# Transformer layers with mixed attention and gated feed-forward networks in float32

A Trainium2 kernel in Tile, and a series of changes to it. Each change is traced through the code, then its result is given.

The kernel emits instructions for 256 tokens, held as two halves of 128, while the Python class `Order` keeps a modelled clock that decides which pending generator emits next. The weights listed in `stream` are loaded by DMA into `raws` tiles; ScalarE copies each unit to a float32r high part and VectorE subtracts to get the low part, and TensorE forms each product with such a unit from three matmuls over high and low parts. Rings such as `banks`, `slots` and `pairs` hand fixed tiles from one user to the next, and `Mark` objects hold back the emission of a reader until its producer has been emitted. Each feed-forward network runs 11 steps of 256 hidden columns, keeping the four output sums in four PSUM banks. `pin` fixes the order of the instructions given to it on each engine, and the framework derives the semaphores from the order in which accesses to each tile are emitted.

## The inputs

The reference program's inputs, by name, type and shape:

~~~text
x: float32 [1, 256, 1024]
norm_mix_pre: float32 [1, 1024]
norm_mix_post: float32 [1, 1024]
w_in: float32 [1, 1024, 5128]
b_f: float32 [1, 8]
conv_w: float32 [1, 3, 512]
w_branch: float32 [1, 2, 512, 1024]
w_out: float32 [1, 1024, 1024]
norm_ffn_pre: float32 [1, 1024]
norm_ffn_post: float32 [1, 1024]
w_gate_up: float32 [1, 1024, 5632]
w_down: float32 [1, 2816, 1024]
c_2: float32 [1, 1024]
rel_bias_2: float32 [32, 8]
ada_w_2: float32 [2, 1024, 6144]
ada_b_2: float32 [2, 6144]
norm_g_2: float32 [2, 4, 1024]
moba_w_qkv_2: float32 [1, 1024, 3072]
moba_w_o_2: float32 [1, 1024, 1024]
diff_w_qkv_2: float32 [1, 1024, 3072]
diff_w_o_2: float32 [1, 1024, 1024]
diff_lambda_2: float32 [1, 4, 64]
diff_subln_g_2: float32 [1, 128]
ffn_w_in_2: float32 [2, 1024, 5632]
ffn_w_out_2: float32 [2, 2816, 1024]
~~~

## The kernel

This version passes the check below. Parts that the changes do not touch are left out, as marked.

~~~python
import heapq
import math
from contextlib import ExitStack
import numpy as np
import concourse.bass as bass
import concourse.tile as tile
from concourse import mybir
from concourse._compat import with_exitstack
from concourse.masks import make_identity
F32 = mybir.dt.float32
F32R = mybir.dt.float32r
AF = mybir.ActivationFunctionType
OP = mybir.AluOpType
AX = mybir.AxisListType
PSUM = bass.MemoryType.PSUM
DRAM = bass.MemoryType.DRAM
P = 128
D = 1024
NKT = D // P
HID = 2816
STEPS = HID // 256
EPS = 1e-6
NEG = -1e30
LAMBDA_INIT = 0.8 - 0.6 * math.exp(-0.3 * 1)
START = 3.0
SLACK = 0.5
ENOUGH = 4
STOCK = 9
ADA_START, ADA_EARLY, ADA_LATE = 30.0, 5.5, 8.0
HEADS_1, HEADS_2 = 9.0, 2.0
LAG = 3
class Mark:
    def __init__(self, t=None):
        self.t = t
class Gain:
    def __init__(self):
        self.tile, self.load = None, Mark()
        self.marks = [self.load]
class Ring:
    def __init__(self, tiles):
        self.free = [[0.0, t] for t in tiles]
    def when(self):
        return min((t for t, _ in self.free), default=None)
    def take(self):
        one = min(self.free, key=lambda r: r[0])
        self.free.remove(one)
        return one[1]
    def give(self, one, t):
        self.free.append([t, one])
class Lane:
    def __init__(self, order, eng, fixed, per):
        self.order, self.eng, self.fixed, self.per = order, eng, fixed, per
        self.free, self.last, self.table = 0.0, None, None
    def __getattr__(self, name):
        fn = getattr(self.eng, name)
        def call(out, *args, after=0.0, **kw):
            self.order.pin(self, fn(out, *args, **kw))
            n = math.prod((args[0] if name == "reduce_sum" else out).shape[1:])
            aps = sum(hasattr(v, "shape") for v in (*args[1:], kw.get("scale"), kw.get("bias"), kw.get("accum_out")))
            cost = self.fixed + self.per * n
            src = args[0] if args and hasattr(args[0], "tensor") else None
            if src is not None and src.tensor.name.startswith("bank"):
                cost -= 0.042 if name == "activation" else 0.0
            elif name == "tensor_scalar":
# ... lines 65 to 67 left out
            elif name in ("tensor_scalar", "scalar_tensor_tensor"):
                cost += 0.06 * (aps - (name[0] == "s"))
            if name == "activation" and args[1] not in (AF.Copy, AF.Square, AF.Identity, AF.Abs) and args[1] != self.table:
                self.table = args[1]
                cost += 1.3
            start = max(self.free, after, self.order.now)
            self.free = start + cost
            return self.free + 0.15
        return call
class Order:
    def __init__(self, tc):
        nc = tc.nc
        self.tc, self.nc, self.now, self.seq = tc, nc, 0.0, 0
        self.tasks, self.dma_free, self.urgent = [], 0.0, 0
        self.fill = lambda force=False: None
        self.pe = Lane(self, nc.tensor, 0, 0)
        self.A = Lane(self, nc.scalar, 0.093, 1 / 1200)
        self.V = Lane(self, nc.vector, 0.065, 1 / 960)
        self.G = Lane(self, nc.gpsimd, 0.46, 0)
        self.S = Lane(self, nc.sync, 0, 0)
    def pin(self, lane, one):
        if lane.last is not None:
            self.tc.add_manual_dep(one.ins, lane.last.name,
                                   mybir.DependencyInfo(mybir.DependencyClass.NoSync, mybir.DependencyReason.DATA),
                                   reason="program order")
        lane.last = one.ins
    def dma(self, out, src, lane=None):
        lane = lane or self.S
        self.pin(lane, lane.eng.dma_start(out, src))
        self.dma_free = max(self.dma_free, self.now + 1.2) + 4 * math.prod(out.shape) / 360e3
        return self.dma_free + 1.1
    def mm(self, out, lhsT, rhs, start, stop, shared=False):
        self.pin(self.pe, self.nc.tensor.matmul(out, lhsT, rhs, start=start, stop=stop, skip_group_check=shared))
        n = math.prod(out.shape[1:])
        self.now += n / 2400 * (1 if rhs.dtype == F32R else 4)
        return self.now + 0.2
    def tr(self, out, src, ident):
        self.pin(self.pe, self.nc.tensor.transpose(out, src, ident))
        self.now += 0.107
        return self.now + 0.2
    def spawn(self, gen, at=0.0):
        self.seq += 1
        heapq.heappush(self.tasks, (max(at, self.now), self.seq, gen))
    def pump(self):
        while self.tasks and self.tasks[0][0] <= self.now:
            _, seq, gen = heapq.heappop(self.tasks)
            t = next(gen, None)
            if t is not None:
                heapq.heappush(self.tasks, (max(t, self.now + 0.01), seq, gen))
        self.fill()
    def idle(self, to):
        while self.now < to:
            self.now = min(to, self.now + 0.1)
            self.pump()
    def wait(self, mark):
        t0 = self.now
        while mark.t is None:
            self.idle(self.now + 0.1)
            assert self.now < t0 + 300, "nothing sets the mark"
        self.idle(mark.t)
    def hold(self, ring):
        while ring.when() is None:
            self.idle(self.now + 0.1)
        self.idle(ring.when())
        return ring.take()
    def until(self, *marks):
        for m in marks:
            while m.t is None or m.t > self.now:
                yield self.now + 0.1 if m.t is None else m.t
    def get(self, ring):
        while ring.when() is None or ring.when() > self.now:
            yield self.now + 0.1 if ring.when() is None else ring.when()
        return ring.take()
class Unit:
    def __init__(self, raw, at, w, where):
        self.raw, self.at, self.w, self.where = raw, at, w, where
        self.slot, self.ready, self.uses, self.fresh = None, None, 2, True
class Raw:
    def __init__(self, ap, nk, w, where):
        self.ap, self.nk, self.w = ap, nk, w
        per = max(1, w // 512)
        cw = w // per
        self.units = [Unit(self, i * cw, cw, where) for i in range(nk * per)]
        self.tile, self.arrival, self.left = None, None, nk * per
@with_exitstack
def block_kernel(ctx: ExitStack, tc: tile.TileContext, a: dict, onehot: bass.AP, out: bass.AP):
    nc = tc.nc
    o = Order(tc)
    A, V, G = o.A, o.V, o.G
    ps_out = out.rearrange("b s d -> (b s) d")
    cst = ctx.enter_context(tc.tile_pool(name="cst", bufs=1))
    psum = ctx.enter_context(tc.tile_pool(name="psum", bufs=1, space=PSUM))
    dram = ctx.enter_context(tc.tile_pool(name="dram", bufs=1, space=DRAM))
    def ring(pool, name, n, shape, dtype=F32):
        return Ring([pool.tile(shape, dtype, name=f"{name}{i}") for i in range(n)])
    def small(name, shape, dtype=F32):
        return cst.tile(shape, dtype, name=name)
    banks = ring(psum, "bank", 8, [P, 512])
    raws = ring(cst, "raw", 3, [P, 2048])
    araws = ring(cst, "araw", 2, [P, 1024])
    slots = Ring([(small(f"hi{i}", [P, 512], F32R), small(f"lo{i}", [P, 512], F32R)) for i in range(16)])
    st = ring(cst, "st", 4, [P, 528])
    ch = ring(cst, "ch", 3, [P, 512])
    ep = ring(cst, "ep", 4, [P, 384])
    gains = ring(cst, "gain", 2, [P, D])
    asum = ring(cst, "asum", 2, [P, 512])
# ... lines 174 to 176 left out
    def tiny_tile():
        tiny_at[0] += 1
        return tiny[tiny_at[0] % len(tiny)]
    pairs = ring(cst, "pair", 4, [P, 4, 256], F32R)
    x = [small(f"x{h}", [P, D]) for h in range(2)]
    hT = (small("hTh", [P, NKT, 256], F32R), small("hTl", [P, NKT, 256], F32R))
    stream = []
    def cols(w, c0, n, where, kt=NKT):
        v = w.rearrange("(k p) c -> p k c", p=P)
        for k0 in range(0, kt, 4):
            stream.append(Raw(v[:, k0:k0 + 4, c0:c0 + n], 4, n, where))
    def square(w, where):
        v = w.rearrange("(k p) c -> p k c", p=P)
        for k0 in (0, 4):
            for n in range(2):
                stream.append(Raw(v[:, k0:k0 + 4, n * 512:(n + 1) * 512], 4, 512, where))
    def ffn_stream(w_gu, w_dn, where):
        gu = w_gu.rearrange("(k p) (g c) -> p k g c", p=P, g=2)
        dn = w_dn.rearrange("(k p) c -> p k c", p=P)
        def up(s):
            for k0 in (0, 4):
                stream.append(Raw(gu[:, k0:k0 + 4, :, s * 256:(s + 1) * 256], 4, 512, where))
        def down(s):
            stream.append(Raw(dn[:, 2 * s:2 * s + 2, :], 2, 1024, where))
        up(0)
        up(1)
        down(0)
        for s in range(2, STEPS - 1):
            up(s)
            if s - 1 < STEPS - LAG:
                down(s - 1)
        up(STEPS - 1)
        for s in range(STEPS - LAG, STEPS):
            down(s)
# ... lines 211 to 219 left out
    ffn_stream(a["w_gate_up"][0], a["w_down"][0], 1)
    for l, nm in enumerate(("moba", "diff")):
        qkv = a[f"{nm}_w_qkv_2"][0]
        for c0 in (0, D, 512, D + 512, 2 * D, 2 * D + 512):
# ... lines 224 to 226 left out
    units = [u for r in stream for u in r.units]
    pos = dict(raw=0, unit=0, lo=0, use=0, scope=None, first=0)
    more = Ring([])
    def issue_raw():
        r = stream[pos["raw"]]
        pos["raw"] += 1
        r.tile = raws.take()
        if len(r.ap.shape) == 4:
            dst = r.tile.rearrange("p (k g c) -> p k g c", g=2, c=r.w // 2)
            for g in range(2):
                r.arrival = o.dma(dst[:, :, g], r.ap[:, :, g])
        else:
            r.arrival = o.dma(r.tile[:, :r.nk * r.w].rearrange("p (k c) -> p k c", c=r.w), r.ap)
    def fill(force=False):
        slack = SLACK if not o.urgent or pos["lo"] - pos["first"] < ENOUGH else 0.0
        while True:
            while pos["raw"] < len(stream) and raws.when() is not None and raws.when() <= o.now:
                issue_raw()
            some = False
            if pos["unit"] < len(units) and pos["unit"] - pos["lo"] < 3:
                u = units[pos["unit"]]
                pool = more if u.where and more.when() is not None and more.when() <= o.now else slots
                come = u.raw.arrival is not None and u.raw.arrival <= o.now
                place = pool.when() is not None and pool.when() <= o.now
                if come and place and (force or A.free <= o.now + slack):
                    some = True
                    pos["unit"] += 1
                    u.pool, u.slot = pool, pool.take()
                    u.hi, u.lo = (t[:, :u.w] for t in u.slot)
                    u.hi_ready = A.activation(u.hi, u.raw.tile[:, u.at:u.at + u.w], AF.Copy)
            if pos["lo"] < pos["unit"]:
                u = units[pos["lo"]]
                if force or max(V.free, u.hi_ready) <= o.now + slack:
                    some = True
                    pos["lo"] += 1
                    u.ready = V.tensor_sub(u.lo, u.raw.tile[:, u.at:u.at + u.w], u.hi.bitcast(F32), after=u.hi_ready)
                    u.raw.left -= 1
                    if not u.raw.left:
                        raws.give(u.raw.tile, u.ready)
            force = False
            if not some:
                return
    def split(hi, lo, src, after=0.0):
        t = A.activation(hi, src, AF.Copy, after=after)
        return V.tensor_sub(lo, src, hi.bitcast(F32), after=t)
    def take(n):
        got = [u for r in stream[pos["use"]:pos["use"] + n] for u in r.units]
        pos["use"] += n
        return got
    def use(u):
        t0 = o.now
        while u.ready is None:
            fill(True)
            if u.ready is None:
                o.idle(o.now + 0.1)
            assert o.now < t0 + 300, "no place for the next weights"
        o.idle(u.ready)
        if u.fresh:
            pos["first"] += 1
        u.fresh = False
        u.uses -= 1
        return u.hi, u.lo
    def triple(ps, xh, xl, u, start=False, stop=False):
        wh, wl = use(u)
        o.mm(ps, xh, wh, start, False)
        o.pump()
        o.mm(ps, xh, wl, False, False)
        o.pump()
        t = o.mm(ps, xl, wh, False, stop)
        if not u.uses:
            u.pool.give(u.slot, t)
        o.pump()
        return t
    def product(ps, pair, h, ks, us, marks=None, first=True, last=True):
        n = len(us)
        for i, (k, u) in enumerate(zip(ks, us)):
            if marks is not None:
                o.wait(marks[h][k // 4])
            c = slice(h * P, (h + 1) * P)
            t = triple(ps, pair[0][:, k, c], pair[1][:, k, c], u, first and i == 0, last and i == n - 1)
        return t
    def turned_product(us, blocks, marks):
        for k, u in enumerate(us):
            for h in range(2):
                o.wait(marks[h][k // 4])
            u.uses = 1
            wh, wl = use(u)
            xh, xl = hT[0][:, k], hT[1][:, k]
            last = k == len(us) - 1
            for ps, cs in blocks:
                for i, c in enumerate(cs):
                    out, w = ps[:, i * 256:(i + 1) * 256], slice(c, c + P)
                    o.mm(out, wh[:, w], xh, k == 0 and i == 0, False, True)
                    o.pump()
                    o.mm(out, wh[:, w], xl, False, False, True)
                    o.pump()
                    t = o.mm(out, wl[:, w], xh, False, last and i == len(cs) - 1, True)
                    o.pump()
            u.pool.give(u.slot, t)
        return t
    allk = range(NKT)
    def marks2():
        return [[Mark(), Mark()] for _ in range(2)]
    def group(us, w, task, marks, hs=(0, 1)):
        for h in hs:
            ps = o.hold(banks)
            t = product(ps[:, :w], hT, h, allk, us, marks)
            o.spawn(task(h, ps), t)
    x_in = [[Mark(), Mark()] for _ in range(2)]
    xin = a["x"].rearrange("b (h p) d -> h p (b d)", p=P)
    vec = {}
    def rows(*wanted, lane=None):
        n = sum(k for _, _, k in wanted)
        got, e, r = small(f"cols{n}", [P, n]), o.hold(ep), 0
        t = e[:n, :P]
        for name, ap, k in wanted:
            arrival = o.dma(t[r:r + k, :], ap, lane)
            vec[name] = got[:, r:r + k]
            r += k
        return got, e, arrival
    def turn_rows(got, e, arrival, mark):
        yield arrival
        n = got.shape[1]
        t = e[:n, :P]
        tp = yield from o.get(banks)
        r = o.tr(tp[:, :n], t, ident[:n, :n])
        ep.give(e, r)
        yield r
        mark.t = V.tensor_copy(got, tp[:, :n])
        banks.give(tp, mark.t)
    def load_x(h):
        for n in range(2):
            c = slice(n * 512, (n + 1) * 512)
            x_in[h][n].t = o.dma(x[h][:, c], xin[h][:, c])
    load_x(0)
# ... lines 362 to 376 left out
    o.now = START
    def rstd(dst, parts, n=1, pair=True):
        t = tiny_tile()
        if pair:
            r = V.scalar_tensor_tensor(t[:, :1], parts[:, 0:1], EPS, parts[:, 1:2], op0=OP.add, op1=OP.add)
        else:
            r = V.tensor_scalar(t[:, :n], parts, EPS, None, op0=OP.add)
        yield r
        yield G.tensor_tensor(dst, t[:, :n], mhalf.to_broadcast([P, n]), op=OP.pow)
    def squares(srcs, marks):
        parts = tiny_tile()
        for i, s in enumerate(srcs):
            yield from o.until(marks[i])
            t = A.activation(junk, s, AF.Square, scale=1.0 / 32.0, accum_out=parts[:, i:i + 1])
        yield t
        return parts
    def evacuate(tp, h, k0, g, sh, mark, on_act=False):
        c = slice(h * P, (h + 1) * P)
        full = yield from o.get(ch)
        f4 = full.rearrange("p (k t) -> p k t", t=P)
        t4 = tp.rearrange("p (k t) -> p k t", t=P)
        for j in range(0, 4, 2):
            k = k0 + j
            if sh is None:
                r = V.tensor_mul(f4[:, j:j + 2], t4[:, j:j + 2], g[:, k:k + 2].unsqueeze(2).to_broadcast([P, 2, P]))
            for i in (j, j + 1) if sh is not None else ():
                if on_act:
                    r = A.activation(f4[:, i], t4[:, i], AF.Identity, scale=g[:, k0 + i:k0 + i + 1], bias=sh[:, k0 + i:k0 + i + 1])
# ... lines 405 to 409 left out
            yield r
            hi, lo = (m[:, k:k + 2, c] for m in hT)
            r = A.activation(hi, f4[:, j:j + 2], AF.Copy)
            o.spawn(low(lo, f4[:, j:j + 2], hi, mark, full, j), r)
    def low(lo, src, hi, mark, full, j):
        r = V.tensor_sub(lo, src, hi.bitcast(F32))
        if j:
            mark.t = r
            ch.give(full, r)
        return
        yield
    def chain(h, ys, gb, marks=None, g=None, sh=None, ready=()):
        yield from o.until(*gb.marks, *ready)
        yield from o.until(ys[0][1])
        o.urgent += 1
        parts, yg, xm = tiny_tile(), [Mark(), Mark()], [Mark(), Mark()]
        def scaled_y(n):
            yg[n].tile = yield from o.get(ch)
            yg[n].t = V.tensor_mul(yg[n].tile, ys[n][0], gb.tile[:, n * 512:(n + 1) * 512])
            banks.give(ys[n][0], yg[n].t)
        for n in range(2):
            yield from o.until(ys[n][1])
            r = A.activation(junk, ys[n][0], AF.Square, scale=1.0 / 32.0, accum_out=parts[:, n:n + 1])
            o.spawn(scaled_y(n), r)
        yield r
# ... lines 435 to 441 left out
        if h:
            gains.give(gb.tile, o.now + 2.0)
        if marks is None:
            for n in range(2):
                yield xm[n].t
# ... lines 447 to 470 left out
    def load_gain(src, gain):
        gain.tile = yield from o.get(gains)
        gain.load.t = o.dma(gain.tile, src.to_broadcast([P, D]))
# ... lines 474 to 547 left out
    def scope(**kinds):
        stack, got = ExitStack(), {}
        for name, (n, shape, dtype) in kinds.items():
            got[name] = ring(stack.enter_context(tc.tile_pool(name=name, bufs=1, reuse_waits="tile")), name, n, shape, dtype)
        return stack, got
    def widen(stack, marks):
        yield from o.until(*marks)
        stack.close()
        pos["scope"], sc = scope(wp=(16, [P, 512], F32R))
        tiles = [t for _, t in sc["wp"].free]
        more.free = [[0.0, (tiles[2 * i], tiles[2 * i + 1])] for i in range(8)]
    def narrow():
        more.free = []
        pos["scope"].close()
        pos["scope"] = None
    def turn_probs(e, pt, on_act):
        tp = yield from o.get(banks)
        for j in range(3):
            r = o.tr(tp[:, j * P:(j + 1) * P], e[:, j * P:(j + 1) * P], ident)
        ep.give(e, r)
        yield r
        if isinstance(pt, list):
            pt.append((yield from o.get(ep)))
            pt = pt[0]
        r = A.activation(pt, tp[:, :384], AF.Copy) if on_act else V.tensor_copy(pt, tp[:, :384])
        banks.give(tp, r)
        return r
# ... lines 575 to 598 left out
    def normalize(e, sums):
        yield V.reciprocal(sums, sums)
        for i, sl in enumerate(cuts2):
            r = A.activation(e[:, sl], e[:, sl], AF.Copy, scale=sums[:, i:i + 1])
        yield r
    hm = marks2()
    rs0, rsq, rs_mark = [small(f"rs{h}", [P, 1]) for h in range(2)], [small(f"rsq{h}", [P, 1]) for h in range(2)], [Mark(), Mark()]
    def turn_x(h):
        for n in range(2):
            yield from o.until(x_in[h][n])
            tp = yield from o.get(banks)
            for j in range(4):
                r = o.tr(tp[:, j * P:(j + 1) * P], x[h][:, (n * 4 + j) * P:(n * 4 + j + 1) * P], ident)
            yield r
            yield from o.until(pre_mark)
            yield from evacuate(tp, h, n * 4, vec["mix_pre"], None, hm[h][n])
        parts = yield from squares([x[h][:, n * 512:(n + 1) * 512] for n in range(2)], hm[h])
        yield from rstd(rs0[h], parts)
        rs_mark[h].t = V.tensor_scalar(rsq[h], rs0[h], 0.125, None, op0=OP.mult)
# ... lines 618 to 635 left out
    def forget(h, ps):
        yield from o.until(rs_mark[h], bf_mark)
        z_mark[h].t = V.scalar_tensor_tensor(zf[:, h], ps[:, 0:8], rs0[h], bf, op0=OP.mult, op1=OP.add)
        banks.give(ps, A.activation(gb_s[h][:, 0:252], ps[:, 8:260], AF.Copy, scale=rs0[h]))
    def keep_gb(h, ps):
        yield from o.until(rs_mark[h])
        gb_mark[h].t = A.activation(gb_s[h][:, 252:512], ps[:, :260], AF.Copy, scale=rs0[h])
        banks.give(ps, gb_mark[h].t)
# ... lines 644 to 665 left out
    def keep_gc(h, ps):
        gc_s[h] = yield from o.get(st)
        gc_mark[h].t = A.activation(gc_s[h][:, :512], ps, AF.Copy, scale=rs0[h])
        banks.give(ps, gc_mark[h].t)
# ... lines 670 to 735 left out
    def keep_v0(h, ps):
        v_mark[h].t = A.activation(v0[h], ps, AF.Copy, scale=rs0[h])
        banks.give(ps, v_mark[h].t)
        return
        yield
    heads_mark = [Mark() for _ in range(8)]
    def forget_pair(pr):
        yield from o.until(*q_mark, *k_mark)
        ob = None
        for hd in (2 * pr, 2 * pr + 1):
# ... lines 746 to 757 left out
            r = o.mm(ob[ro, P:256], v0[1][:, hd * 64:(hd + 1) * 64], pt[:, 256:], False, True)
            ep.give(pt, r)
        yield r
        yb_mark[pr].t = split(ybT[0][:, pr], ybT[1][:, pr], ob[:, :256])
        banks.give(ob, yb_mark[pr].t)
        done.append(pr)
        if len(done) == 4:
            for v in v0:
                gp.give(v, o.now)
    done = []
    def forget_heads():
        yield from o.until(*v_mark)
        for pr in range(4):
            o.spawn(forget_pair(pr))
            yield o.now + HEADS_1
    line_d = dram.tile([8, 384], F32, name="line_d")
    rep_d = dram.tile([8, P, 384], F32, name="rep_d")
    tab = small("tab", [33, 8])
    nc.vector.memset(tab[32:33, :], NEG)
    def position_table():
# ... lines 778 to 780 left out
        tp = yield from o.get(banks)
        r = o.mm(tp[:8, :384], tab, ohs[:33, :384], True, True)
        st.give(ohs, r)
        yield r
# ... lines 785 to 792 left out
    us_f = take(2)
    fb = [o.hold(banks) for _ in range(2)]
    bf_mark = Mark(o.dma(bf, a["b_f"].to_broadcast([P, 8])))
    for k0 in (0, 4):
        for h in range(2):
            t = product(fb[h][:, :260], hT, h, range(k0, k0 + 4), us_f[k0:k0 + 4], hm, k0 == 0, k0 == 4)
            if k0:
                o.spawn(forget(h, fb[h]), t)
# ... lines 801 to 810 left out
    o.spawn(convolve())
    group(take(2), 512, lambda h, ps: augmented(qa, h, ps, True, q_mark[h]), None)
    group(take(2), 512, lambda h, ps: augmented(ka, h, ps, False, k_mark[h]), None)
    group(take(2), 512, keep_v0, None)
    o.spawn(forget_heads())
    sg, sg_mark = {}, {(i, h): Mark() for i in range(4) for h in range(2)}
    def keep_gate(h, ps, i):
        sg[i, h] = yield from o.get(gp)
        r = A.activation(sg[i, h], ps, AF.Copy, scale=rs0[h])
        banks.give(ps, r)
        yield r
    def sigmoids():
        yield from o.until(*heads_mark)
        for i in range(4):
            for h in range(2):
                while (i, h) not in sg:
                    yield o.now + 0.1
                sg_mark[i, h].t = A.activation(sg[i, h], sg[i, h], AF.Sigmoid)
                yield A.free
# ... lines 830 to 837 left out
    def weigh(h, ps, n):
        yield from o.until(sg_mark[n, h])
        weighed[n, h].t = V.tensor_mul(sg[n, h], sg[n, h], ps)
        banks.give(ps, weighed[n, h].t)
    for n in range(2):
        us = take(1)
        o.wait(ya_mark)
        for h in range(2):
            ps = o.hold(banks)
            t = product(ps, yaT, h, range(4), us)
            o.spawn(weigh(h, ps, n), t)
    ub = [take(1) for _ in range(2)]
    mm = marks2()
    def merge(h, ps, n):
        yield from o.until(sg_mark[2 + n, h])
# ... lines 853 to 861 left out
        yield r
        hi, lo = (m[:, n * 4:n * 4 + 4, h * P:(h + 1) * P] for m in hT)
        mm[h][n].t = split(hi, lo, tp.rearrange("p (k t) -> p k t", t=P))
        banks.give(tp, mm[h][n].t)
    for m in yb_mark:
        o.wait(m)
    for h in range(2):
        for n in range(2):
            ps = o.hold(banks)
            t = product(ps, ybT, h, range(4), ub[n])
            o.spawn(merge(h, ps, n), t)
    def project(xs, gb, give, **kw):
        us = take(4)
        hm = marks2()
        for h in range(2):
            ys = [(o.hold(banks), Mark()) for _ in range(2)]
            o.spawn(chain(h, ys, gb, hm, **kw))
            for k0 in (0, 4):
                for n in range(2):
                    pair, ks, m = xs(k0)
                    i = k0 // 4 * 2 + n
                    if m is not None:
                        o.wait(m[h])
                    t = product(ys[n][0], pair, h, ks, us[i * 4:i * 4 + 4], None, k0 == 0, k0 == 4)
                    if k0:
                        ys[n][1].t = t
        for p in give:
            pairs.give(p, t)
        return hm
    def ffn(hm, gb, **kw):
        ys = []
        acts, act_mark, turned_mark, us_of, dn = {}, {}, {}, {}, {}
        last = kw.pop("last", False)
        out_marks = None if last else marks2()
        def activate(s, h, ps):
            e = yield from o.get(ep)
            t = e[:, :256]
            yield A.activation(t, ps[:, 0:256], AF.Silu)
            r = V.tensor_mul(t, t, ps[:, 256:512])
            banks.give(ps, r)
            yield r
            tp = yield from o.get(banks)
            for j in range(2):
                r = o.tr(tp[:, j * P:(j + 1) * P], t[:, j * P:(j + 1) * P], ident)
            ep.give(e, r)
            yield r
            while s not in acts:
                if pairs.when() is not None and pairs.when() <= o.now:
                    acts[s] = pairs.take()
                else:
                    yield o.now + 0.1
            c = slice(h * P, (h + 1) * P)
            act_mark[s, h].t = split(acts[s][:, 0:2, c], acts[s][:, 2:4, c], tp[:, :256].rearrange("p (j t) -> p j t", t=P))
            banks.give(tp, act_mark[s, h].t)
        def activate_turned(s, j, ps):
            e = yield from o.get(ep)
            t = e[:, :256]
            yield A.activation(t, ps[:, 0:256], AF.Silu)
            r = V.tensor_mul(t, t, ps[:, 256:512])
            banks.give(ps, r)
            yield r
            while s not in acts:
                if pairs.when() is not None and pairs.when() <= o.now:
                    acts[s] = pairs.take()
                else:
                    yield o.now + 0.1
            turned_mark[s, j].t = split(acts[s][:, j], acts[s][:, 2 + j], t)
            ep.give(e, turned_mark[s, j].t)
        def up_turned(s):
            turned_mark[s, 0], turned_mark[s, 1] = Mark(), Mark()
            bs = [o.hold(banks) for _ in range(2)]
            t = turned_product(take(2), [(b, (j * P, 256 + j * P)) for j, b in enumerate(bs)], hm)
            for j, b in enumerate(bs):
                o.spawn(activate_turned(s, j, b), t)
        def up(s, h):
            if s not in us_of:
                us_of[s] = take(2)
            act_mark[s, h] = Mark()
            ps = o.hold(banks)
            t = product(ps, hT, h, allk, us_of[s], hm)
            o.spawn(activate(s, h, ps), t)
        def down(s, h, n):
            if s not in dn:
                dn[s] = take(1)
            c = slice(h * P, (h + 1) * P)
            for j in range(2):
                o.wait(turned_mark[s, j] if (s, j) in turned_mark else act_mark[s, h])
                t = triple(ys[h][n][0], acts[s][:, j, c], acts[s][:, 2 + j, c], dn[s][2 * j + n],
                           s == 0 and j == 0, s == STEPS - 1 and j == 1)
            if s == STEPS - 1:
                ys[h][n][1].t = t
            if h and n:
                pairs.give(acts[s], t)
        def downs(s):
            for h in range(2):
                for n in range(2):
                    down(s, h, n)
        for h in range(2):
            for s in range(2):
                up(s, h)
        ys += [[(o.hold(banks), Mark()) for _ in range(2)] for _ in range(2)]
        downs(0)
        for s in range(2, STEPS - 1):
            up_turned(s)
            if s - 1 < STEPS - LAG:
                downs(s - 1)
        us_of[STEPS - 1] = take(2)
        for s in range(STEPS - LAG, STEPS):
            dn[s] = take(1)
        for h in range(2):
            up(STEPS - 1, h)
            o.spawn(chain(h, ys[h], gb, out_marks, **kw))
            for s in range(STEPS - LAG, STEPS):
                for n in range(2):
                    down(s, h, n)
        narrow()
        return out_marks
    def modulated(l, part):
        i = 0 if part == "a" else 2
        ms = [m for what in (f"sh_{part}", f"sc_{part}") for m in ada_done[l, what]]
        return dict(g=fm[l][:, i + 1], sh=fm[l][:, i], ready=ms)
    nlam, sub_g = small("nlam", [P, 1]), small("sub_g", [P, 1])
    def lambdas():
        lam_in = yield from o.get(st)
        lam_s = yield from o.get(ep)
        lam2 = tiny_tile()
        o.dma(sub_g, a["diff_subln_g_2"].rearrange("l d -> d l"))
        yield o.dma(lam_in[:, :256], a["diff_lambda_2"].rearrange("l a d -> l (a d)").to_broadcast([P, 256]))
        for i in range(2):
            r = V.scalar_tensor_tensor(lam_s[:, :64], lam_in[:, i * 128:i * 128 + 64], 1.0,
                                       lam_in[:, i * 128 + 64:i * 128 + 128], op0=OP.mult, op1=OP.mult,
                                       accum_out=lam2[:, i:i + 1])
        st.give(lam_in, r)
        ep.give(lam_s, r)
        yield r
        yield A.activation(lam2[:, :2], lam2[:, :2], AF.Exp)
# ... lines 998 to 1000 left out
    o.spawn(lambdas(), o.now + 3)
    o.spawn(widen(phase, [m for ms in mm for m in ms]))
    hm = project(lambda k0: (hT, range(k0, k0 + 4), [mm[h][k0 // 4] for h in range(2)]), gb_mix,
                 (*yaT, *ybT), g=vec["ffn_pre"])
    gb_ffn = Gain()
    o.spawn(load_gain(a["norm_ffn_post"], gb_ffn))
    hm = ffn(hm, gb_ffn, **modulated(0, "a"))
    def attention(l, hm, gb, **kw):
        d = P if l == 0 else 64
        phase, sc = scope(qp=(3, [P, 4, 256], F32), gp=(5, [P, 512], F32), ptp=(2, [P, 4, 384], F32))
        qks, gp, ptp = sc["qp"], sc["gp"], sc["ptp"]
        tb, tb_mark = {}, [Mark() for _ in range(4)]
        def position_bias():
            for i in range(4):
                tb[i] = yield from o.get(gp)
                tb_mark[i].t = o.dma(tb[i].rearrange("p (h j) -> p h j", h=2),
                                     bass.AP(tensor=rep_d.tensor, offset=rep_d.offset + i * 2 * P * 384 + 127,
                                             ap=[[383, P], [P * 384, 2], [1, 256]]))
        o.spawn(position_bias())
# ... lines 1020 to 1022 left out
        def keep_qk(n, i, h, ps):
# ... lines 1024 to 1026 left out
            yield r
            while (n, i) not in qk:
                if qks.when() is not None and qks.when() <= o.now:
                    qk[n, i] = qks.take()
                else:
# ... lines 1032 to 1041 left out
        def head(n, j):
# ... lines 1043 to 1045 left out
            sums = tiny_tile()[:, :4].rearrange("p (c i) -> p c i", c=2)
            rows_of = [slice(c * 64, c * 64 + d) for c in range(l + 1)]
            es = yield from scores([(q[ro], k[ro]) for ro in rows_of], bias, sums)
            scored[n] = scored.get(n, 0) + 1
# ... lines 1050 to 1057 left out
            else:
                r = V.reciprocal(sums, sums)
                yield r
                r = V.tensor_scalar(sums[:, 1], sums[:, 1], nlam, None, op0=OP.mult)
                for i, sl in enumerate(cuts2):
                    t = A.activation(e[:, sl], e[:, sl], AF.Copy, scale=sums[:, 0, i:i + 1])
                    yield max(r, t)
                    t = V.scalar_tensor_tensor(e[:, sl], es[1][:, sl], sums[:, 1, i:i + 1], e[:, sl],
                                               op0=OP.mult, op1=OP.add)
                ep.give(es[1], t)
                yield t
            pt_mark[n][j].t = yield from turn_probs(e, pts[n][:, j], l == 1)
        def heads(n):
            for j in range(4):
                o.spawn(head(n, j))
                yield o.now + HEADS_2 * (l + 1)
        for n in range(2):
            us = [take(2), take(2)]
            order = [(h, i) for h in range(2) for i in range(2)]
            if n:
                order = [(h, i) for i in range(2) for h in range(2)]
            for h, i in order:
                group(us[i], 512, lambda h, ps, i=i, n=n: keep_qk(n, i, h, ps), hm, (h,))
            o.spawn(heads(n), o.now + 2.0)
        vs, v_mark = {}, {(h, n): Mark() for h in range(2) for n in range(2)}
        def keep_v(h, ps, n):
            vs[h, n] = yield from o.get(gp)
            v_mark[h, n].t = A.activation(vs[h, n], ps, AF.Copy)
            banks.give(ps, v_mark[h, n].t)
        oT = [(pairs.take(), pairs.take()) for _ in range(2)]
        pv_mark = [Mark() for _ in range(4)]
        oT_mark = [[Mark() for _ in range(2)] for _ in range(2)]
        def values(h, n):
            yield from o.until(*pt_mark[n], *(v_mark[i, n] for i in range(h + 1)))
            ob = yield from o.get(banks)
            ov = ob.rearrange("p (j t) -> p j t", t=P)
            tv = slice(h * P, (h + 1) * P)
            for j in range(4):
                terms = [(vs[0, n], pts[n][:, j, tv])]
                if h:
                    terms.append((vs[1, n], pts[n][:, j, 256:384]))
                for i, (v, p) in enumerate(terms):
                    v = v[:, j * P:(j + 1) * P]
                    lhsT, rhs = (v, p) if l == 0 else (p, v)
# ... lines 1102 to 1140 left out
def t5_onehot():
    oh = np.zeros((33, 384), np.float32)
    for i in range(384):
        rel = 255 - i
        if rel < 0:
            oh[32, i] = 1.0
            continue
        b = rel if rel < 16 else min(16 + int(math.log(rel / 16) / math.log(128) * 16), 31)
        oh[b, i] = 1.0
    return oh
_INS = ["x", "norm_mix_pre", "norm_mix_post", "w_in", "b_f", "conv_w", "w_branch", "w_out", "norm_ffn_pre",
# ... lines 1152 to 1154 left out
def kernel(**inputs):
# ... lines 1156 to 1159 left out
    for name in _INS:
        v = np.ascontiguousarray(inputs[name])
        arrays[f"in_{name}_dram"] = v
        aps[name] = nc.dram_tensor(f"in_{name}_dram", v.shape, mybir.dt.from_np(v.dtype), kind="ExternalInput").ap()
    oh = t5_onehot()
    arrays["t5_onehot"] = oh
    oh_ap = nc.dram_tensor("t5_onehot", oh.shape, F32, kind="ExternalInput").ap()
    out = nc.dram_tensor("out_0_dram", (1, 256, 1024), F32, kind="ExternalOutput").ap()
# ... lines 1168 to 1172 left out
~~~

## The check

Each version is built for the chip and then run in the instruction-level simulator with its race detector on. The run must end, and the outputs must be finite and agree with the reference within bounds. A version can fail by a data race (a PSUM bank conflict among them), a semaphore race, a deadlock, NaN or inf, wrong values, a read of memory that it has not written, or a refusal by the build. The simulator fills memory that was never written with NaN and refuses most reads of bytes that still belong to an earlier tile. Tile gives a tile its slot at its first write; tiles of one tag take their slots in the order in which the code first writes them, while other ready work may be reordered; a deadlock over slots is found when the kernel is built.

## Change 1, to the kernel above

~~~diff
--- before.py
+++ after.py
@@ -96,8 +96,8 @@
         self.pin(lane, lane.eng.dma_start(out, src))
         self.dma_free = max(self.dma_free, self.now + 1.2) + 4 * math.prod(out.shape) / 360e3
         return self.dma_free + 1.1
-    def mm(self, out, lhsT, rhs, start, stop, shared=False):
-        self.pin(self.pe, self.nc.tensor.matmul(out, lhsT, rhs, start=start, stop=stop, skip_group_check=shared))
+    def mm(self, out, lhsT, rhs, start, stop):
+        self.pin(self.pe, self.nc.tensor.matmul(out, lhsT, rhs, start=start, stop=stop))
         n = math.prod(out.shape[1:])
         self.now += n / 2400 * (1 if rhs.dtype == F32R else 4)
         return self.now + 0.2
@@ -141,7 +141,7 @@
 class Unit:
     def __init__(self, raw, at, w, where):
         self.raw, self.at, self.w, self.where = raw, at, w, where
-        self.slot, self.ready, self.uses, self.fresh = None, None, 2, True
+        self.slot, self.ready, self.uses = None, None, 2
 class Raw:
     def __init__(self, ap, nk, w, where):
         self.ap, self.nk, self.w = ap, nk, w
@@ -281,9 +281,8 @@
                 o.idle(o.now + 0.1)
             assert o.now < t0 + 300, "no place for the next weights"
         o.idle(u.ready)
-        if u.fresh:
+        if u.uses == 2:
             pos["first"] += 1
-        u.fresh = False
         u.uses -= 1
         return u.hi, u.lo
     def triple(ps, xh, xl, u, start=False, stop=False):
@@ -890,7 +889,7 @@
         return hm
     def ffn(hm, gb, **kw):
         ys = []
-        acts, act_mark, turned_mark, us_of, dn = {}, {}, {}, {}, {}
+        acts, act_mark, us_of, dn = {}, {}, {}, {}
         last = kw.pop("last", False)
         out_marks = None if last else marks2()
         def activate(s, h, ps):
@@ -910,29 +909,8 @@
                     acts[s] = pairs.take()
                 else:
                     yield o.now + 0.1
-            c = slice(h * P, (h + 1) * P)
-            act_mark[s, h].t = split(acts[s][:, 0:2, c], acts[s][:, 2:4, c], tp[:, :256].rearrange("p (j t) -> p j t", t=P))
+            act_mark[s, h].t = split(acts[s][:, h], acts[s][:, 2 + h], tp[:, :256])
             banks.give(tp, act_mark[s, h].t)
-        def activate_turned(s, j, ps):
-            e = yield from o.get(ep)
-            t = e[:, :256]
-            yield A.activation(t, ps[:, 0:256], AF.Silu)
-            r = V.tensor_mul(t, t, ps[:, 256:512])
-            banks.give(ps, r)
-            yield r
-            while s not in acts:
-                if pairs.when() is not None and pairs.when() <= o.now:
-                    acts[s] = pairs.take()
-                else:
-                    yield o.now + 0.1
-            turned_mark[s, j].t = split(acts[s][:, j], acts[s][:, 2 + j], t)
-            ep.give(e, turned_mark[s, j].t)
-        def up_turned(s):
-            turned_mark[s, 0], turned_mark[s, 1] = Mark(), Mark()
-            bs = [o.hold(banks) for _ in range(2)]
-            t = turned_product(take(2), [(b, (j * P, 256 + j * P)) for j, b in enumerate(bs)], hm)
-            for j, b in enumerate(bs):
-                o.spawn(activate_turned(s, j, b), t)
         def up(s, h):
             if s not in us_of:
                 us_of[s] = take(2)
@@ -943,10 +921,10 @@
         def down(s, h, n):
             if s not in dn:
                 dn[s] = take(1)
-            c = slice(h * P, (h + 1) * P)
+            o.wait(act_mark[s, h])
             for j in range(2):
-                o.wait(turned_mark[s, j] if (s, j) in turned_mark else act_mark[s, h])
-                t = triple(ys[h][n][0], acts[s][:, j, c], acts[s][:, 2 + j, c], dn[s][2 * j + n],
+                c = slice(j * P, (j + 1) * P)
+                t = triple(ys[h][n][0], acts[s][:, h, c], acts[s][:, 2 + h, c], dn[s][2 * j + n],
                            s == 0 and j == 0, s == STEPS - 1 and j == 1)
             if s == STEPS - 1:
                 ys[h][n][1].t = t
@@ -962,7 +940,8 @@
         ys += [[(o.hold(banks), Mark()) for _ in range(2)] for _ in range(2)]
         downs(0)
         for s in range(2, STEPS - 1):
-            up_turned(s)
+            up(s, 0)
+            up(s, 1)
             if s - 1 < STEPS - LAG:
                 downs(s - 1)
         us_of[STEPS - 1] = take(2)
~~~

The change removes `activate_turned` and `up_turned`, runs `up` for both halves at every step, re-indexes `acts[s]` by half, and drops the `shared` argument and `fresh` flag. Two things are to be checked: whether `down` reads each block of `acts[s]` where the `split` in `activate` wrote it, and whether no executed call of `o.mm`, those in `turned_product` included, still passes a sixth argument.

The pair `acts[s]` has shape `[P, 4, 256]`. `activate` for half `h` transposes hidden block `j` into `tp[:, j * P:(j + 1) * P]`, and `split(acts[s][:, h], acts[s][:, 2 + h], tp[:, :256])` stores high parts in row `h` and low parts in row `2 + h`, block `j` at columns 128j to 128j + 127. `down` reads `acts[s][:, h, c]` and `acts[s][:, 2 + h, c]` with `c = slice(j * P, (j + 1) * P)`, the same places, against `dn[s][2 * j + n]`. One split fills both blocks and sets `act_mark[s, h]`, so one wait covers both values of `j`.

`mm` now takes `out, lhsT, rhs, start, stop`, and `triple` passes these five. The six-argument calls stand in `turned_product`, which `up_turned` called. The diff deletes `up_turned`; steps 2 to 9 call `up`, hence `product` and `triple`.

`turned_product` was where `u.uses = 1` preceded a first use. Under `triple` the first use finds `u.uses == 2`, so `pos["first"]` counts as `fresh` did, and the second use returns the slot.

Verdict: it passes the check.

Result: the version passed the check.

## Change 2, on top of change 1

This one passes the check and is taken as given; a later change starts from it.

~~~diff
--- before.py
+++ after.py
@@ -304,25 +304,6 @@
             c = slice(h * P, (h + 1) * P)
             t = triple(ps, pair[0][:, k, c], pair[1][:, k, c], u, first and i == 0, last and i == n - 1)
         return t
-    def turned_product(us, blocks, marks):
-        for k, u in enumerate(us):
-            for h in range(2):
-                o.wait(marks[h][k // 4])
-            u.uses = 1
-            wh, wl = use(u)
-            xh, xl = hT[0][:, k], hT[1][:, k]
-            last = k == len(us) - 1
-            for ps, cs in blocks:
-                for i, c in enumerate(cs):
-                    out, w = ps[:, i * 256:(i + 1) * 256], slice(c, c + P)
-                    o.mm(out, wh[:, w], xh, k == 0 and i == 0, False, True)
-                    o.pump()
-                    o.mm(out, wh[:, w], xl, False, False, True)
-                    o.pump()
-                    t = o.mm(out, wl[:, w], xh, False, last and i == len(cs) - 1, True)
-                    o.pump()
-            u.pool.give(u.slot, t)
-        return t
     allk = range(NKT)
     def marks2():
         return [[Mark(), Mark()] for _ in range(2)]
~~~

## Change 3, to the kernel above

~~~diff
--- before.py
+++ after.py
@@ -943,10 +943,10 @@
         def down(s, h, n):
             if s not in dn:
                 dn[s] = take(1)
-            c = slice(h * P, (h + 1) * P)
+            o.wait(act_mark[s, h])
             for j in range(2):
-                o.wait(turned_mark[s, j] if (s, j) in turned_mark else act_mark[s, h])
-                t = triple(ys[h][n][0], acts[s][:, j, c], acts[s][:, 2 + j, c], dn[s][2 * j + n],
+                c = slice(j * P, (j + 1) * P)
+                t = triple(ys[h][n][0], acts[s][:, h, c], acts[s][:, 2 + h, c], dn[s][2 * j + n],
                            s == 0 and j == 0, s == STEPS - 1 and j == 1)
             if s == STEPS - 1:
                 ys[h][n][1].t = t
@@ -962,7 +962,8 @@
         ys += [[(o.hold(banks), Mark()) for _ in range(2)] for _ in range(2)]
         downs(0)
         for s in range(2, STEPS - 1):
-            up_turned(s)
+            up(s, 0)
+            up(s, 1)
             if s - 1 < STEPS - LAG:
                 downs(s - 1)
         us_of[STEPS - 1] = take(2)
~~~

The change makes the middle steps of `ffn` call `up` for each half instead of `up_turned`, and makes `down` wait on `act_mark[s, h]` and index `acts[s]` by half. Two things are to be checked: whether `acts[s][:, h, c]` in `down` names the block that the `split` in `activate` wrote for half `h`, and whether `act_mark[s, h]` covers every block `down` then reads.

In `activate`, `c = slice(h * P, (h + 1) * P)`, and the split writes `acts[s][:, 0:2, c]` and `acts[s][:, 2:4, c]`. Hidden block `j` of half `h` thus lies in row `j`, columns 128h to 128h + 127, its low part two rows further on. The new `down` reads row `h`, columns 128j to 128j + 127. The two agree only where `h` equals `j`. For half 0 with `j` = 1, row 0, columns 128 to 255 is the place of block 0 of half 1. For half 1 with `j` = 0, row 1, columns 0 to 127 is the place of block 1 of half 0.

`act_mark[s, h]` is set by half `h`'s split, which fills only that half's columns, so it does not cover the crossed block. At step 10, `down(s, 0, n)` is emitted before `up(STEPS - 1, 1)`, and the pair still holds a former owner's numbers there.

The index fault is met first, in `downs(0)`. From then on two of the four `(h, j)` products of each step add other tokens and another hidden block into `ys[h][n]`, so the sums are wrong.

Verdict: it gives wrong values.

Result: the version gave wrong values.

~~~text
output 0 (1, 256, 1024): relative error 7.086e-01 (under 2e-2 is asked for); farthest at (0, 213, 862): -5.349155426025391 for 4.209647178649902
~~~

## Change 4, on top of change 2

~~~diff
--- before.py
+++ after.py
@@ -141,7 +141,7 @@
 class Unit:
     def __init__(self, raw, at, w, where):
         self.raw, self.at, self.w, self.where = raw, at, w, where
-        self.slot, self.ready, self.uses = None, None, 2
+        self.slot, self.ready, self.uses, self.fresh = None, None, 2, True
 class Raw:
     def __init__(self, ap, nk, w, where):
         self.ap, self.nk, self.w = ap, nk, w
@@ -870,7 +870,7 @@
         return hm
     def ffn(hm, gb, **kw):
         ys = []
-        acts, act_mark, us_of, dn = {}, {}, {}, {}
+        acts, act_mark, turned_mark, us_of, dn = {}, {}, {}, {}, {}
         last = kw.pop("last", False)
         out_marks = None if last else marks2()
         def activate(s, h, ps):
@@ -902,10 +902,10 @@
         def down(s, h, n):
             if s not in dn:
                 dn[s] = take(1)
-            o.wait(act_mark[s, h])
+            c = slice(h * P, (h + 1) * P)
             for j in range(2):
-                c = slice(j * P, (j + 1) * P)
-                t = triple(ys[h][n][0], acts[s][:, h, c], acts[s][:, 2 + h, c], dn[s][2 * j + n],
+                o.wait(turned_mark[s, j] if (s, j) in turned_mark else act_mark[s, h])
+                t = triple(ys[h][n][0], acts[s][:, j, c], acts[s][:, 2 + j, c], dn[s][2 * j + n],
                            s == 0 and j == 0, s == STEPS - 1 and j == 1)
             if s == STEPS - 1:
                 ys[h][n][1].t = t
~~~

The change adds a `fresh` field to `Unit` and an empty `turned_mark` to `ffn`, and makes `down` index `acts[s]` by `j` with columns chosen by `h`. Two things are to be checked: whether the mark that `down` waits on covers the writes of every block it reads, and whether `acts[s][:, j, c]` holds what the `split` in `activate` stores for half `h` and block `j`.

`ffn` creates `turned_mark` as `{}` and no step of it adds a key, so the conditional in `down` always picks `act_mark[s, h]`. That mark is set by half `h`'s `split(acts[s][:, h], acts[s][:, 2 + h], tp[:, :256])`, which fills rows `h` and `2 + h`. With `h` = 0 and `j` = 1, `down` reads rows 1 and 3, which half 1 writes under `act_mark[s, 1]`. The wait does not cover them. At step 10, `down(s, 0, n)` is emitted before `up(STEPS - 1, 1)`, so these rows still hold a former owner's numbers.

Where both halves have written, the contents are crossed as well. Block `j` of half `h` is stored in row `h`, columns 128j to 128j + 127, while `acts[s][:, j, c]` names row `j`, columns 128h to 128h + 127. Half 0 with `j` = 1 gets block 0 of half 1, and half 1 with `j` = 0 gets block 1 of half 0. This is met first, from `downs(0)` on. `triple` multiplies these blocks by `dn[s][2 * j + n]` and adds them into `ys[h][n]`, so two of the four products of each step are wrong.

Verdict: it gives wrong values.

Result: the version gave wrong values.

~~~text
output 0 (1, 256, 1024): relative error 7.086e-01 (under 2e-2 is asked for); farthest at (0, 213, 862): -5.349155426025391 for 4.209660053253174
~~~
